# A change to a kernel

A Trainium2 kernel in raw Bass. Each change is traced through the code before it is run; then its result is given, and at the end why.

## The inputs

From the reference program:

~~~python
D_MODEL = 1024
BATCH = 1
SEQ = 512
DEPTH = 1
GLA_HEADS = 4
GLA_DK = 128
GLA_DV = 256
GLA_GATE_RANK = 16
GLA_GATE_NORM = 16.0
GLA_CHUNK = 64
SWA_HEADS = 16
SWA_KV_HEADS = 4
SWA_HEAD_DIM = 64
SWA_WINDOW = 128
SWA_BLOCK = 128
ROPE_THETA = 500000.0
ROPE_DIM = SWA_HEAD_DIM // 4
PEER_HEADS = 8
PEER_NKEYS = 128
PEER_EXPERTS = PEER_NKEYS * PEER_NKEYS
PEER_QDIM = 256
PEER_TOPK = 16
PEER_TOKEN_BLOCK = 128
NORM_EPS = 1e-6
GLA_KW = GLA_HEADS * GLA_DK
GLA_VW = GLA_HEADS * GLA_DV
SWA_QW = SWA_HEADS * SWA_HEAD_DIM
SWA_KVW = SWA_KV_HEADS * SWA_HEAD_DIM
IN_SPLITS = (GLA_KW, GLA_KW, GLA_VW, GLA_VW, GLA_GATE_RANK, SWA_QW, SWA_KVW, SWA_KVW, D_MODEL, D_MODEL)
IN_WIDTH = sum(IN_SPLITS)
IN_SPLIT_POINTS = tuple(int(v) for v in np.cumsum(IN_SPLITS)[:-1])
N_HEADS_A = 8
HEAD_DIM_A = 64
ROPE_DIM_A = HEAD_DIM_A // 4
NOPE_DIM_A = HEAD_DIM_A - ROPE_DIM_A
KV_RANK = 128
IDX_HEADS = 8
IDX_DIM = 32
IDX_ROPE_DIM = IDX_DIM // 4
TOPK_MAX = 256
N_HEADS_B = 8
def setup_inputs(seed=0):
    out = dict(first_inputs(seed))
    for name, value in second_inputs(seed + 1).items():
        if name != "x":
            out[name + "_2"] = value
    return out
def setup_inputs(seed=0):
    import zlib
    import numpy as np
    out = dict(_drawn_inputs(seed))
    spreads = {}
    factors = {'norm_mix_g': 3.385,
     'b_gk': 3.519,
     'gla_norm_g': 6.246,
     'q_norm_g': 8.0,
     'k_norm_g': 8.0,
     'attn_sinks': 64.0,
     'norm_ffn_g': 8.0,
     'w_peer_q': 3.375,
     'peer_sub_keys': 3.372,
     'peer_u': 3.667,
     'peer_v': 3.343,
     'g_mix_2': 3.458,
     'g_kv_2': 28.946,
     'g_out_a_2': 64.0,
     'g_out_b_2': 64.0,
     'g_ffn_2': 37.198}
    for name, (base, spread) in spreads.items():
        noise = np.random.default_rng([zlib.crc32(name.encode()), seed]).standard_normal(out[name].shape)
        drawn = base * np.exp(spread * noise) if base else spread * noise
        out[name] = jnp.asarray(drawn.astype(out[name].dtype))
    for name, factor in factors.items():
        out[name] = (out[name] * factor).astype(out[name].dtype)
    return out
~~~

## The kernel

This version passes the check below. Parts that the changes do not touch are left out, as marked.

~~~python
from contextlib import ExitStack
import numpy as np
import concourse.bass as bass
from concourse import mybir
F32 = mybir.dt.float32
F32R = mybir.dt.float32r
F16 = mybir.dt.float16
I32 = mybir.dt.int32
U32 = mybir.dt.uint32
ALU = mybir.AluOpType
ACT = mybir.ActivationFunctionType
AX = mybir.AxisListType
T, D = 512, 1024
NB = T // 128
NC = D // 128
EPS = 1e-6
NEG = -1e30
GONE = -3e38
# ... lines 19 to 22 left out
UNIT = 2048
ND = T - 128
GATE = 2.0 ** 15
def const_table():
    p = np.arange(128)
    cols, at = [], {}
# ... lines 29 to 56 left out
        self.sem, self.points, self.n = sem, points, 0
    def up(self, *names, by=1):
        self.n += by
        for name in names:
            self.points[name] = (self.sem, self.n)
        return by
    def now(self):
        return self.sem, self.n
class Waits:
    def __init__(self, engine):
        self.engine, self.seen = engine, {}
    def wait_ge(self, sem, value):
        if value > self.seen.get(id(sem), 0):
            self.engine.wait_ge(sem, value)
            self.seen[id(sem)] = value
# ... lines 72 to 76 left out
def build(nc, inp, out, at, gbuf, hbuf, xbuf, mod_d):
    with ExitStack() as ctx:
        ncst = sum(n for _, n in at.values())
        cst = ctx.enter_context(nc.sbuf_tensor("cst", [128, ncst], F32))
        Xt = ctx.enter_context(nc.sbuf_tensor("xres", [128, NB * D], F32))
        Hh = ctx.enter_context(nc.sbuf_tensor("ht_hi", [128, NC * T], F32R))
        Hl = ctx.enter_context(nc.sbuf_tensor("ht_lo", [128, NC * T], F32R))
        ring = ctx.enter_context(nc.sbuf_tensor("ring", [128, R * UNIT], F32))
        parts = ctx.enter_context(nc.sbuf_tensor("parts", [128, 2 * 2 * UNIT], F32R))
        SCR = 26632
# ... lines 87 to 92 stand in the diff
        def steps(name):
            if name not in all_steps:
                all_steps[name] = Steps(ctx.enter_context(nc.semaphore(name)), points)
            return all_steps[name]
        def at_point(*name):
            return points[name] if counted else points.get(name, (None, 0))
        counted = False
        P, A, V, G = steps("pe_done"), steps("act_done"), steps("dve_done"), steps("pool_done")
        dm_x = [steps(f"x_landed{b}") for b in range(NB)]
        dm_cst = steps("constants_landed")
        dm_slot = [steps(f"unit_landed{i}") for i in range(R)]
        dm_h = [steps(f"h_kept{i}") for i in range(2)]
# ... lines 105 to 111 stand in the diff
        def c(name):
            o, n = at[name]
            return cst[:, o:o + n]
        def at_(o, n):
            assert o + n <= SCR
            return scr[:, o:o + n]
# ... lines 118 to 120 left out
        def bc(ap, shape):
            return ap.broadcast_to(shape)
        def row(name):
            return inp[name] if len(inp[name].shape) == 1 else inp[name].rearrange("o d -> (o d)")
        X = Xt[:, :].rearrange("p (b d) -> p b d", b=NB)
# ... lines 126 to 128 left out
        one = c("one")
        bank_of, user, held, turn = {}, {}, set(), [0]
        def psum(key):
            b = bank_of.get(key, 0)
            return PSt[:, b * 512:(b + 1) * 512]
# ... lines 134 to 188 left out
        before = dict(zip(split_units[2:], split_units))
# ... lines 190 to 216 left out
        def cview(v, n):
            return v[:, 0:NC * n].rearrange("p (c n) -> p c n", c=NC)
# ... lines 219 to 222 left out
        def matmuls(e, ps, pairs, *names):
            n = len(pairs)
            for i, (l, r) in enumerate(pairs):
                ins = e.matmul(ps, l, r, start=(i == 0), stop=(i == n - 1))
# ... lines 227 to 240 left out
        def transposes(e, w, key, srcs, *names):
            ps = bank(w, key)
            for j, src in enumerate(srcs):
                ins = e.transpose(ps[:, j * 128:(j + 1) * 128], src, ident)
            ins.then_inc(P.sem, P.up(("ps", key), *names))
# ... lines 246 to 272 left out
        class Norm:
# ... lines 274 to 303 left out
            def dve(self, e, w):
                w.wait_ge(*at_point(*self.ready))
                w.wait_ge(*at_point("rstd", self.tag))
                for b in range(NB):
# ... lines 308 to 312 left out
                    ins = e.scalar_tensor_tensor(out=h, in0=X[:, b, :], scalar=self.ss[:, b:b + 1], in1=self.gain,
                                                 op0=ALU.mult, op1=ALU.mult)
                    if self.shift is not None:
                        ins.then_inc(V.sem, V.up())
                        w.wait_ge(*V.now())
                        ins = e.tensor_tensor(h, h, self.shift, ALU.add)
# ... lines 319 to 328 left out
        def sp_load_x(e, w):
            for b in range(NB):
                e.dma_start(X[:, b, :], inp["x"][0, b * 128:(b + 1) * 128, :]).then_inc(
                    dm_x[b].sem, dm_x[b].up(("x", b), by=16))
        def sp_row(e, name, dst, src):
            s = steps(name)
            e.dma_start(dst, src.partition_broadcast(128)).then_inc(s.sem, s.up((name,), by=16))
        def sp_small(e, name, dst, src):
            s = steps(name)
            e.dma_start(dst, src).then_inc(s.sem, s.up((name,), by=16))
# ... lines 339 to 341 left out
        QT, KT, BT, A1, A2, A3, A4 = [heads(2048 * i) for i in range(7)]
# ... lines 343 to 350 left out
        gn = at_(24720, 256)
# ... lines 352 to 406 stand in the diff
                V.sem, V.up(("free", key), ("mod_done", part)))
        def ada_turn(e, w):
            for part in range(2):
                w.wait_ge(*at_point("mod_done", part))
            ps = bank(w, ("modt",))
            e.transpose(ps[0:48, 0:128], md, ident).then_inc(P.sem, P.up(("ps", ("modt",))))
        U = number
        def gla_sp(e, w):
            w.wait_ge(*at_point("turned", "n1", NB - 1))
            w.wait_ge(*at_point("ht", "n1"))
            s = steps("gla_small_landed")
            e.dma_start(WK[0:16, :], flat2("w_gk2")).then_inc(s.sem, s.up(by=16))
            e.dma_start(WK[16:17, :], inp["b_gk"]).then_inc(s.sem, s.up(("gla_gate_weights",), by=16))
            sp_row(e, "gla_norm_gain", gn, row("gla_norm_g"))
            sp_small(e, "ada_bias", bd, inp["b_ada_2"])
            ada_load(e, w, 0)
# ... lines 423 to 436 stand in the diff
        def gla_pe(e, w):
# ... lines 438 to 440 left out
            for name in ("gq", "gk"):
                for s in range(2):
                    m = U[name, s]
# ... lines 444 to 450 stand in the diff
                    w.wait_ge(*at_point("gla_gate_weights"))
# ... lines 452 to 454 left out
            for s in range(4):
                m = U["gv", s]
# ... lines 457 to 475 stand in the diff
                transposes(e, w, ("ket", blk), [A4[:, j, blk * 128:(blk + 1) * 128] for j in range(4)])
            for blk in range(NB):
                ps = bank(w, ("att", blk))
                for h in range(4):
                    names = [("ps", ("att", blk))] if h == 3 else []
                    tk = slice(blk * 128, (blk + 1) * 128)
# ... lines 482 to 486 left out
            for blk in range(NB):
# ... lines 488 to 492 left out
                for half in range(2):
                    lo = half * 64
                    for h in range(4):
                        if (blk, half) != (0, 0):
                            w.wait_ge(*at_point("state", 2 * blk + half - 1, h))
                        e.matmul(PSt[lo:lo + 64, h * 512:h * 512 + 256], QT[:, h, blk * 128 + lo:blk * 128 + lo + 64],
                                 st[:, h, :], start=False, stop=True, skip_group_check=True).then_inc(
                                     P.sem, P.up(("ps", ("o", blk, h))))
                        take_bank(w, 4 + h, ("s", blk, half, h))
                        e.matmul(PSt[:, (4 + h) * 512:(4 + h) * 512 + 256], KE[lo:lo + 64, blk, h * 128:(h + 1) * 128],
                                 VV[lo:lo + 64, blk, h * 256:(h + 1) * 256], start=True, stop=True).then_inc(
                                     P.sem, P.up(("ps", ("s", blk, half, h)), ("scan_pe",)))
        AT = LA
        def gla_act(e, w):
            split_hi(e, w, U["gl", 0] + 1)
            for name, dst in (("gq", QT), ("gk", KT)):
# ... lines 509 to 511 left out
                if name == "gq":
                    for blk in range(NB):
# ... lines 514 to 523 stand in the diff
                    put_act(e, w, ("gv", s, blk), VV[:, blk, s * 256:(s + 1) * 256], psum(("gv", s, blk))[:, 0:256])
# ... lines 525 to 527 left out
            e.activation(A2, A1, ACT.Exp, scale=-1.0).then_inc(A.sem, A.up(("e2",)))
            w.wait_ge(*A.now())
            e.activation(A1, A1, ACT.Exp).then_inc(A.sem, A.up(("e1",)))
# ... lines 531 to 537 stand in the diff
                    put_act(e, w, ("gr", s, blk), X[:, blk, s * 256:(s + 1) * 256], psum(("gr", s, blk))[:, 0:256],
# ... lines 539 to 553 left out
        def gla_dve(e, w):
# ... lines 555 to 558 left out
            for name, dst in (("gq", QT), ("gk", KT)):
# ... lines 560 to 562 left out
                if name == "gq":
                    for blk in range(NB):
                        w.wait_ge(*at_point("la_log", blk))
# ... lines 566 to 578 left out
            e.tensor_tensor(ch(A1), ch(BT), bref, ALU.subtract).then_inc(V.sem, V.up(("b_ref",)))
# ... lines 580 to 584 left out
            e.scalar_tensor_tensor(out=A1, in0=QT, scalar=qscale, in1=A1, op0=ALU.mult, op1=ALU.mult).then_inc(V.sem, V.up())
            w.wait_ge(*V.now())
            w.wait_ge(*at_point("e3"))
# ... lines 588 to 597 stand in the diff
            for blk in range(NB):
                w.wait_ge(*at_point("ps", ("att", blk)))
                e.copy_predicated(AT[:, blk, :].rearrange("p (h t) -> p h t", h=4),
                                  bc(c("cmask").bitcast(I32).unsqueeze(1), [128, 4, 128]),
# ... lines 602 to 627 left out
                e.tensor_tensor(OA[:, blk, :], OA[:, blk, :], X[:, blk, :], ALU.mult).then_inc(V.sem, V.up(("oa",)))
# ... lines 629 to 635 left out
        ssq, ssk, gq, gk, snk, mrow1, nrow1, den1, es1 = [
# ... lines 637 to 648 left out
        def sliding_sp(e, w):
            w.wait_ge(*at_point("scan_pe"))
            w.wait_ge(*at_point("root", "gla"))
            s = steps("swa_small_landed")
# ... lines 653 to 660 stand in the diff
            if part < 2:
                m = U["ga", s]
                v = unit(w, m)
                cols_major(e, w, ("ga", s, j), v, j * 128, *([("used", m)] if j else []))
            else:
                m = U["wa", s]
# ... lines 667 to 673 left out
        def branch_act(e, w, f):
            s, part = f // 4, f % 4
# ... lines 676 to 679 left out
            if part < 2:
                if s:
                    w.wait_ge(*at_point("ma", s - 1, part))
                put_act(e, w, ("ga", s, part), SG[:, part, :], psum(("ga", s, part)), ("ga", s, part), func=ACT.Sigmoid)
        def branch_dve(e, w, f):
            s, part = f // 4, f % 4
            j = part % 2
            if part == 0:
                split_lo(e, w, U["ga", s] + 1)
# ... lines 689 to 694 stand in the diff
                    V.sem, V.up(("free", ("wa", s, j)), ("ma", s, j)))
# ... lines 696 to 704 left out
        def turn_a_pe(e, w):
            w.wait_ge(*at_point("oa"))
# ... lines 707 to 714 left out
        def sliding_pe(e, w):
            for s in range(6):
                m = U["sqkv", s]
# ... lines 718 to 720 left out
                if s == 0:
# ... lines 722 to 727 stand in the diff
            w.wait_ge(*at_point("kt2", 0))
            w.wait_ge(*at_point("kt2", 1))
            for n in range(NB):
                SSv, PT, L, k0 = span1(n)
                for g in range(6):
                    if g < 4:
                        for par in range(2):
                            ps = bank(w, ("lg", n, g, par))
                            for m in range(2):
                                h = 4 * g + par + 2 * m
                                names = [("ps", ("lg", n, g, par))] if m else []
                                matmuls(e, ps[:, m * L:(m + 1) * L],
# ... lines 740 to 745 stand in the diff
                            transposes(e, w, ("tp", n, g - 2, kt),
                                       [SSv[:, 4 * (g - 2) + j, kt * 128:(kt + 1) * 128] for j in range(4)], ("pt_pe", n))
                w.wait_ge(*at_point("pt", n))
                for g in range(4):
                    ps = bank(w, ("pv", n, g))
                    for par in range(2):
                        for kt in range(L // 128):
                            ins = e.matmul(
# ... lines 754 to 757 left out
                    ins.then_inc(P.sem, P.up(("ps", ("pv", n, g)), ("pv_pe", n)))
# ... lines 759 to 824 left out
        def sliding_dve(e, w):
# ... lines 826 to 846 left out
            for n in range(NB):
                SSv, PT, L, k0 = span1(n)
                for g in range(6):
                    if g < 4:
# ... lines 851 to 864 left out
                        w.wait_ge(*V.now())
# ... lines 866 to 871 stand in the diff
                        e.tensor_tensor(den1[:, hs], den1[:, hs], es1[:, hs], ALU.add).then_inc(V.sem, V.up())
# ... lines 873 to 875 left out
                        e.tensor_tensor(SSv[:, hs, :], SSv[:, hs, :], bc(den1[:, hs].unsqueeze(2), [128, 4, L]),
# ... lines 877 to 880 left out
        GT = at_(0, 4096).rearrange("p (c t) -> p c t", c=NC)
        OBh, OBl = [parts_at(6144 + 4096 * k, 4096).rearrange("p (c t) -> p c t", c=NC) for k in range(2)]
# ... lines 883 to 909 stand in the diff
                v = unit(w, m)
                for j in range(2):
                    ps = bank(w, ("wb", s, j))
# ... lines 913 to 926 stand in the diff
            w.wait_ge(*A.now())
            for k in range(4):
                cs = slice(2 * k, 2 * k + 2)
                e.activation(OBh[:, cs, :], OBT[:, cs, :], ACT.Copy).then_inc(A.sem, A.up(("ob_high", k)))
            for s in range(4):
                split_hi(e, w, U["gb", s] + 1)
# ... lines 933 to 988 left out
        def peer_order():
# ... lines 990 to 1013 left out
            chosen = False
            for tb in range(NB):
# ... lines 1016 to 1019 left out
                chosen = True
# ... lines 1021 to 1033 left out
        class Peer:
# ... lines 1035 to 1142 left out
            def fetch(self, e, w, g):
# ... lines 1144 to 1150 left out
                e.dma_start(self.GB[g % 3].rearrange("p b j t -> p (b j t)"), gbuf[g].rearrange("p b n -> p (b n)")).then_inc(
                    s.sem, s.up((self.tag, "g_landed", g), by=16))
# ... lines 1153 to 1157 left out
                e.dma_start(self.HB[g % 2].rearrange("p j t -> p (j t)"), hbuf[g]).then_inc(
                    s.sem, s.up((self.tag, "h_landed", g), by=16))
            def pe(self, e, w):
                tag, nq = self.tag, self.nq
                self.norm.pe(e, w)
                w.wait_ge(*at_point("ht", self.norm.tag))
                for s in range(nq // 2):
                    m = U[tag + "q", s]
# ... lines 1166 to 1174 stand in the diff
                if nq == 16:
                    mk = U["p1k", 0]
# ... lines 1177 to 1179 left out
                n = nq // 4
# ... lines 1181 to 1221 left out
            def down_pe(self, e, w):
                tag = self.tag
                for u in range(NU):
# ... lines 1225 to 1229 left out
                    for blk in range(1, NB):
                        for s in range(2):
# ... lines 1232 to 1237 left out
                            for k, (l, r) in enumerate(pairs):
                                ins = e.matmul(PSt[:, b * 512:(b + 1) * 512], l, r, start=(u == 0 and k == 0),
                                               stop=(u == NU - 1 and k == 5), skip_group_check=True)
                            if u == NU - 1:
                                ins.then_inc(P.sem, P.up(("ps", (tag, "y", b)), ("used", m)))
                            elif b == 7:
                                ins.then_inc(P.sem, P.up(("used", m), (tag, "down", u)))
            def act(self, e, w):
                tag, nq = self.tag, self.nq
                self.norm.act_root(e, w)
                self.norm.act(e, w)
                for s in range(nq // 2):
# ... lines 1250 to 1256 stand in the diff
                for tb in range(NB):
# ... lines 1258 to 1260 left out
                e.activation(self.iota_a, bc(c("iota")[:, 0:16].unsqueeze(2), [128, 16, 16]), ACT.Copy)
                e.activation(self.iota16, c("iota"), ACT.Copy).then_inc(
                    A.sem, A.up((tag, "iota4")))
                for kind, a, b, _ in order:
                    if kind == "up":
                        self.up_act(e, w, a, b)
                    if kind == "pick" and b == 15:
                        w.wait_ge(*self.pt("less_max", a))
                        GA = self.GA
                        e.activation(GA, GA, ACT.Exp).then_inc(A.sem, A.up((tag, "gate_exp", a)))
                    if kind == "turn" and a:
# ... lines 1272 to 1274 left out
                        for r in range(2):
                            src = psum(key)[:, 128 * r:128 * r + 128].rearrange("p (g t) -> p g t", t=8).unsqueeze(3)
                            e.activation(self.RT[:, gs, r, :, :], bc(src, [128, 16, 8, 2]), ACT.Copy).then_inc(
# ... lines 1278 to 1293 left out
            def spread_act(self, e, w, i):
                u = i // 4
                for g in range(2):
# ... lines 1297 to 1301 left out
                    e.activation(self.GS[u % 2][:, :, t0:t0 + 4].rearrange("p i t -> p t i"),
                                 psum(key).rearrange("p (t i) -> p t i", t=4), ACT.Copy, scale=1.0 / GATE).then_inc(
# ... lines 1304 to 1317 left out
            def dve(self, e, w):
                tag, nq = self.tag, self.nq
                self.norm.dve_root(e, w)
                self.norm.dve(e, w)
                for s in range(nq // 2):
# ... lines 1323 to 1330 stand in the diff
                    if kind == "up":
# ... lines 1332 to 1408 left out
            def places(self, e, w):
                P0, A0, A1, S1 = self.PD
# ... lines 1411 to 1432 left out
            def top16(self, e, w, i, n, src, work, vals, idx):
                w.wait_ge(*V.now())
                for g in range(n):
                    if i == 0:
                        ins = e.max(vals[:, g, 0:8], src[:, g, :])
                    if i == 1:
                        ins = e.max_index(idx[:, g, 0:8], vals[:, g, 0:8], src[:, g, :])
                    if i == 2:
                        ins = e.match_replace(work[:, g, :], vals[:, g, 0:8], src[:, g, :], GONE)
                    if i == 3:
                        ins = e.max(vals[:, g, 8:16], work[:, g, :])
                    if i == 4:
                        ins = e.max_index(idx[:, g, 8:16], vals[:, g, 8:16], work[:, g, :])
# ... lines 1446 to 1461 left out
            def add_row(self, e, w, k):
# ... lines 1463 to 1471 left out
                if k == 0 and self.gate is not None:
                    ins = e.tensor_scalar(x0, vr, wk, None, ALU.mult)
                else:
                    ins = e.scalar_tensor_tensor(out=x0, in0=vr, scalar=wk, in1=x0, op0=ALU.mult, op1=ALU.add)
# ... lines 1476 to 1534 left out
            def weigh_low(self, e, w, u):
                for j in range(2):
                    hv = self.HB[u // 2 % 2][:, (2 * u + j) % 4, :]
                    w.wait_ge(*self.pt("w_high", u, j))
                    e.tensor_tensor(self.Wp[u % 4][:, 1, j, :], hv, self.Wp[u % 4][:, 0, j, :].bitcast(F32),
# ... lines 1540 to 1555 stand in the diff
                for kind, a, b, _ in order:
# ... lines 1557 to 1570 left out
                if self.gate is not None:
                    for b in range(2, 8):
                        xv = X[:, b // 2, (b % 2) * 512:(b % 2) * 512 + 512]
                        w.wait_ge(*self.pt("yg", b))
                        e.tensor_tensor(xv, xv, at_(1024 + 512 * b, 512), ALU.add).then_inc(G.sem, G.up((tag, "x", b // 2)))
            def gather(self, e, w, name, table, rows, k):
                s = dm_rows[k % len(rows)]
                e.indirect_dma_start(rows[k % len(rows)], None, table,
                                     bass.IndirectOffsetOnAxis(ap=self.EID[:, k:k + 1], axis=0)).then_inc(
                                         s.sem, s.up((self.tag, name, k), by=16))
# ... lines 1581 to 1585 left out
        def sp_store_x(e, w):
            for b in range(NB):
                w.wait_ge(*at_point("p1", "x", b))
                e.dma_start(xbuf[b], X[:, b, :]).then_inc(dm_xs[b].sem, dm_xs[b].up(("x_stored", b), by=16))
# ... lines 1590 to 1600 left out
        WUK = at_(15360, 512).rearrange("p (j r) -> p j r", j=4)
# ... lines 1602 to 1610 stand in the diff
        AM = [None, at_(23552, 256), at_(23808, 384), at_(24192, 512)]
        QX = [Xt[:, 512 * h:512 * h + 512] for h in range(8)]
# ... lines 1613 to 1666 left out
        def mixers_pe(e, w):
# ... lines 1668 to 1702 left out
            for sb in range(NB):
                ins = e.matmul(ps[:, sb * 128:512], LF[:, sb, :], c("uo")[:, 0:512 - sb * 128],
                               start=(sb == 0), stop=(sb == NB - 1), skip_group_check=True)
            ins.then_inc(P.sem, P.up(("ps", "cum")))
# ... lines 1707 to 1770 left out
        def mixers_act(e, w):
# ... lines 1772 to 1810 left out
            for n in range(1, NB):
                L = 128 * (n + 1)
                for h in range(8):
# ... lines 1814 to 1817 left out
                    e.activation(RL[h % 2][:, 0:L], psum(k)[:, 0:L], ACT.Relu, scale=32.0 ** -0.5).then_inc(
# ... lines 1819 to 1831 left out
            for s in range(2):
                split_hi(e, w, U["qkvb", 4 + s] + 1)
# ... lines 1834 to 1840 stand in the diff
                    latent_act(e, w, i + 1)
# ... lines 1842 to 1846 left out
                if 0 <= i - 1 < COUNT:
# ... lines 1848 to 1853 stand in the diff
                if i < COUNT:
# ... lines 1855 to 1857 left out
                    for hh in range(4):
                        ins = e.activation(SS[:, hh, :], SS[:, hh, :], ACT.Exp, bias=nrow[r][:, hh:hh + 1],
                                           accum_out=den[r][:, hh:hh + 1])
                    ins.then_inc(A.sem, A.up(("exp2", i)))
# ... lines 1862 to 1901 left out
        def mixers_dve(e, w):
# ... lines 1903 to 1942 left out
            e.tensor_tensor(FZ, M2[:, :, 440:448], bc(fb.unsqueeze(1), [128, NB, 8]), ALU.add).then_inc(
# ... lines 1944 to 1952 left out
            for n in range(1, NB):
                L = 128 * (n + 1)
                tok = slice(n * 128, n * 128 + 128)
                for h in range(8):
                    w.wait_ge(*at_point("relu", n, h))
                    wt = IWS[:, n, h:h + 1]
                    if h == 0:
                        e.tensor_scalar(SCO[n], RL[0][:, 0:L], wt, None, ALU.mult).then_inc(V.sem, V.up(("summed", n, h)))
                    else:
                        w.wait_ge(*V.now())
                        e.scalar_tensor_tensor(out=SCO[n], in0=RL[h % 2][:, 0:L], scalar=wt, in1=SCO[n],
                                               op0=ALU.mult, op1=ALU.add).then_inc(V.sem, V.up(("summed", n, h)))
                w.wait_ge(*V.now())
# ... lines 1966 to 1972 stand in the diff
                    weights_dve(e, w, i)
                if 0 <= i - 1 < COUNT:
# ... lines 1975 to 1982 stand in the diff
                L = 128 * (n + 1)
                src = SCO[n] if k % 16 == 0 else SCW[:, 0:L]
                w.wait_ge(*V.now())
                e.max(m8, src).then_inc(V.sem, V.up())
                w.wait_ge(*V.now())
# ... lines 1988 to 1994 stand in the diff
            if i == 0:
# ... lines 1996 to 2182 left out
            peer2.dve(e, w)
            final_dve(e, w)
# ... lines 2185 to 2190 stand in the diff
        for program in (pe_program, act_program, dve_program, pool_program, sp_program):
            program(Counting())
# ... lines 2193 to 2214 left out
def _arrays(inputs):
# ... lines 2216 to 2224 left out
    sent["peer_sub_keys"] = np.ascontiguousarray(a["peer_sub_keys"][0].reshape(16, 128, 128).transpose(2, 0, 1))
    sent["peer_u"] = up_rows(a["peer_u"][0])
    sent["p1_rows_u"] = a["peer_u"][0]
# ... lines 2228 to 2234 stand in the diff
    sent["peer_keys1_2"] = np.ascontiguousarray(a["peer_keys1_2"][0].T)
    sent["peer_keys2_2"] = np.ascontiguousarray(a["peer_keys2_2"][0].T)
# ... lines 2237 to 2244 left out
def make(nc, sent, at):
    inp = {k: nc.dram_tensor(f"in_{k}", v.shape, mybir.dt.from_np(v.dtype), kind="ExternalInput").ap()
# ... lines 2247 to 2261 left out
~~~

## The check

Each version is built for the chip and then run in the instruction-level simulator with its race detector on. The run must end, and the outputs must be finite and agree with the reference within bounds. A version can fail by a data race, a semaphore race, a deadlock, NaN or inf, wrong values, a read of memory that it has not written, or a refusal by the build. The simulator fills memory that was never written with NaN and refuses most reads of bytes that still belong to an earlier tile.

## Change 1, to the kernel above

~~~diff
--- before.py
+++ after.py
@@ -87,6 +87,7 @@
         with nc.sbuf_tensor("scr_parts", [128, SCR], F32R) as scr_r:
             pass
         scr = ctx.enter_context(nc.sbuf_tensor("scr", [128, SCR], F32))
+        mod_t = ctx.enter_context(nc.sbuf_tensor("mod_t", [128, 96], F32))
         PSt = ctx.enter_context(nc.psum_tensor("ps", [128, 8 * 512], F32))
         points = {}
         all_steps = {}
@@ -105,7 +106,7 @@
         dm_g = [steps(f"g_stored{i}") for i in range(2)]
         dm_gl = [steps(f"g_landed{i}") for i in range(3)]
         dm_hl = [steps(f"h_landed{i}") for i in range(2)]
-        dm_mw = [steps(f"ada_landed{i}") for i in range(2)]
+        dm_mw = [steps(f"ada_landed{i}") for i in range(4)]
         dm_rows = [steps(f"rows_landed{i}") for i in range(5)]
         dm_xs = [steps(f"x_stored{b}") for b in range(NB)]
         dm_out = [steps(f"out_stored{b}") for b in range(NB)]
@@ -352,55 +353,67 @@
         OAT = at_(22016, 4096).rearrange("p (c t) -> p c t", c=NC)
         def ch(x):
             return x.rearrange("p h (n k) -> p (h n) k", k=64)
-        ADA = 24
-        ADA_PARTS = [(0, 9), (9, ADA)]
-        ada_in = [[Xt[:, 2048 * k:2048 * k + 2048] for k in range(2)], [at_(22016 + 2048 * k, 2048) for k in range(2)]]
-        ada_acc = [[at_(o + 256 * k, 256) for k in range(4)] for o in (24976, 15360)]
-        md, bd = at_(26112, 48), at_(26160, 48)
-        mrows = at_(26208, 128)
+        ADA, ADA_2, ADA_HALF = 30, 10, 18
         ct = at_(26624, 8)
-        def ada_part(s):
-            return int(s >= ADA_PARTS[1][0])
+        md, bd = mod_t[:, 0:48], mod_t[:, 48:96]
+        mrows = at_(15360, 128)
+        def ada_cols(s):
+            return range(2 * s, 2 * s + 2) if s < ADA_HALF else range(s + ADA_HALF, s + ADA_HALF + 1)
+        def ada_in(s):
+            if s < ADA_2:
+                return Xt[:, 2048 * (s % 2):2048 * (s % 2) + 2048]
+            if s < ADA_HALF:
+                return Xt[:, 2048 * ((s + 1) % 2):2048 * ((s + 1) % 2) + 2048]
+            return Xt[:, 2048 + 1024 * (s % 2):3072 + 1024 * (s % 2)]
+        def ada_acc(s):
+            if s < ADA_2:
+                return at_(24976 + 256 * (s % 4), 256)
+            if s < ADA_HALF:
+                return at_(26112 + 256 * (s % 2), 256)
+            return at_(26112 + 128 * ((s - ADA_HALF) % 4), 128)
         def ada_load(e, w, s):
-            a = ADA_PARTS[ada_part(s)][0]
-            k = (s - a) % 2
-            if s - a >= 2:
+            if ADA_2 <= s < ADA_2 + 2:
+                w.wait_ge(*at_point("oa"))
+            elif s in (ADA_HALF, ADA_HALF + 1):
+                w.wait_ge(*at_point("ada_sum", ADA_HALF - 2))
+            elif s >= 2:
                 w.wait_ge(*at_point("ada_sum", s - 2))
-            e.dma_start(ada_in[ada_part(s)][k], inp["w_ada_2"][s]).then_inc(dm_mw[k].sem, dm_mw[k].up(("ada", s), by=16))
+            cols = ada_cols(s)
+            k = s % 2 + (2 if s >= ADA_HALF else 0)
+            e.dma_start(ada_in(s).rearrange("p (h n) -> p h n", n=1024),
+                        inp["w_ada_2"][cols[0]:cols[-1] + 1].rearrange("h p n -> p h n")).then_inc(
+                            dm_mw[k].sem, dm_mw[k].up(("ada", s), by=16))
         def ada_pool(e, w, s):
-            part = ada_part(s)
-            a = ADA_PARTS[part][0]
-            x = ada_in[part][(s - a) % 2]
+            x = ada_in(s).rearrange("p (h n) -> p h n", n=1024)
+            h = len(ada_cols(s))
             w.wait_ge(*at_point("c_act"))
             w.wait_ge(*at_point("ada", s))
-            e.tensor_tensor(cview(x, 256), cview(x, 256), bc(ct.unsqueeze(2), [128, NC, 256]), ALU.mult).then_inc(G.sem, G.up())
-            for n in (1024, 512):
+            v = x.rearrange("p h (c n) -> p h c n", c=NC)
+            e.tensor_tensor(v, v, bc(ct.unsqueeze(1).unsqueeze(3), [128, h, NC, 128]), ALU.mult).then_inc(G.sem, G.up())
+            for n in (512, 256):
                 w.wait_ge(*G.now())
-                e.tensor_tensor(x[:, 0:n], x[:, 0:n], x[:, n:2 * n], ALU.add).then_inc(G.sem, G.up())
+                e.tensor_tensor(x[:, :, 0:n], x[:, :, 0:n], x[:, :, n:2 * n], ALU.add).then_inc(G.sem, G.up())
             w.wait_ge(*G.now())
-            if s - a >= 4:
-                w.wait_ge(*at_point("ada_read", s - 4))
-            e.tensor_tensor(ada_acc[part][(s - a) % 4], x[:, 0:256], x[:, 256:512], ALU.add).then_inc(
-                G.sem, G.up(("ada_sum", s)))
+            read = {10: None, 11: None, 18: 16, 19: 16, 20: 17, 21: 17}.get(s, s - (4 if s < 10 or s > 21 else 2))
+            if read is not None and read >= 0:
+                w.wait_ge(*at_point("ada_read", read))
+            e.tensor_tensor(ada_acc(s).rearrange("p (h n) -> p h n", n=128), x[:, :, 0:128], x[:, :, 128:256],
+                            ALU.add).then_inc(G.sem, G.up(("ada_sum", s)))
         def ada_pe(e, w, s):
-            part = ada_part(s)
-            a, b = ADA_PARTS[part]
-            key = ("mods", part)
-            if s == a:
+            key = ("mods", int(s >= ADA_2))
+            if s in (0, ADA_2):
                 bank(w, key)
                 held.add(bank_of[key])
             w.wait_ge(*at_point("ada_sum", s))
-            acc = ada_acc[part][(s - a) % 4]
-            e.matmul(psum(key)[:, 2 * s:2 * s + 1], acc[:, 0:128], one, start=True, stop=True)
-            names = [("ps", key)] if s == b - 1 else []
-            e.matmul(psum(key)[:, 2 * s + 1:2 * s + 2], acc[:, 128:256], one, start=True, stop=True).then_inc(
-                P.sem, P.up(("ada_read", s), *names))
-            if s == b - 1:
+            for j, n in enumerate(ada_cols(s)):
+                ins = e.matmul(psum(key)[:, n:n + 1], ada_acc(s)[:, 128 * j:128 * j + 128], one, start=True, stop=True)
+            last = s in (ADA_2 - 1, ADA - 1)
+            ins.then_inc(P.sem, P.up(("ada_read", s), *([("ps", key)] if last else [])))
+            if last:
                 held.discard(bank_of[key])
         def ada_dve(e, w, part):
-            a, b = ADA_PARTS[part]
             key = ("mods", part)
-            cols = slice(2 * a, 2 * b)
+            cols = slice(2 * ADA_2, 48) if part else slice(0, 2 * ADA_2)
             w.wait_ge(*at_point("ps", key))
             w.wait_ge(*at_point("ada_bias"))
             e.tensor_tensor(md[:, cols], psum(key)[:, cols], bd[:, cols], ALU.add).then_inc(
@@ -423,14 +436,14 @@
             ada_load(e, w, 1)
             for m in range(U["gl", 0], U["sqkv", 0]):
                 load(e, w, m + R + 1)
-                if U["gq", 0] <= m < U["gv", 3]:
+                if U["gq", 0] <= m <= U["gv", 3]:
                     ada_load(e, w, 2 + m - U["gq", 0])
         def gla_pool(e, w):
             w.wait_ge(*at_point("turned", "n1", NB - 1))
             w.wait_ge(*at_point("ht", "n1"))
             e.memset(GL[0:17, :], 1.0).then_inc(G.sem, G.up(("gl_ones",)))
             e.memset(st, 0.0).then_inc(G.sem, G.up(("state_zero",)))
-            for s in range(*ADA_PARTS[0]):
+            for s in range(ADA_2):
                 ada_pool(e, w, s)
             w.wait_ge(*at_point("bt_done"))
             e.memset(LA, 0.0).then_inc(G.sem, G.up(("att_zero",)))
@@ -444,7 +457,7 @@
                     v = unit(w, m)
                     cols_major(e, w, (name, s, 0), v, 0)
                     cols_major(e, w, (name, s, 1), v, 128, ("used", m))
-                    for i in {("gq", 1): (0, 1), ("gk", 0): (2,), ("gk", 1): (3,)}.get((name, s), ()):
+                    for i in {("gk", 0): (0, 1, 2), ("gk", 1): (3,)}.get((name, s), ()):
                         ada_pe(e, w, i)
                 if name == "gq":
                     w.wait_ge(*at_point("gl_copied"))
@@ -457,19 +470,19 @@
                 v = unit(w, m)
                 for blk in range(NB):
                     rows_major(e, w, ("gv", s, blk), v, 256, blk, *([("used", m)] if blk == NB - 1 else []))
-                for i in ((4,), (5,), (6,), (7,))[s]:
-                    ada_pe(e, w, i)
+                ada_pe(e, w, 4 + s)
             w.wait_ge(*at_point("la", NB - 1))
             for h in range(4):
                 ps = bank(w, ("bt", h))
                 for blk in range(NB):
                     names = [("ps", ("bt", h)), ("bt_done",)] if blk == NB - 1 else []
                     matmuls(e, ps[:, blk * 128:(blk + 1) * 128], [(LA[:, blk, h * 128:(h + 1) * 128], c("u64"))], *names)
-            ada_pe(e, w, 8)
             for s in range(4):
                 m = U["gr", s]
                 v = unit(w, m)
                 for blk in range(NB):
+                    if (s, blk) in ((0, 1), (0, 2)):
+                        ada_pe(e, w, 7 + blk)
                     rows_major(e, w, ("gr", s, blk), v, 256, blk, *([("used", m)] if blk == NB - 1 else []))
             w.wait_ge(*at_point("k_end"))
             for blk in range(NB):
@@ -514,10 +527,11 @@
                         t1 = A1[:, blk, :]
                         w.wait_ge(*at_point("ps", ("la", blk)))
                         e.activation(t1, psum(("la", blk)), ACT.Abs).then_inc(A.sem, A.up())
-                        w.wait_ge(*A.now())
-                        e.activation(t1, t1, ACT.Exp, scale=-1.0).then_inc(A.sem, A.up())
-                        w.wait_ge(*A.now())
-                        e.activation(t1, t1, ACT.Ln, bias=one).then_inc(A.sem, A.up(("la_log", blk)))
+                    w.wait_ge(*A.now())
+                    e.activation(A1, A1, ACT.Exp, scale=-1.0).then_inc(A.sem, A.up())
+                    w.wait_ge(*A.now())
+                    for blk in range(NB):
+                        e.activation(A1[:, blk, :], A1[:, blk, :], ACT.Ln, bias=one).then_inc(A.sem, A.up(("la_log", blk)))
             for s in range(4):
                 split_hi(e, w, U["gv", s] + 1)
                 for blk in (0, 2):
@@ -531,7 +545,7 @@
             e.activation(A3, BT, ACT.Exp).then_inc(A.sem, A.up(("e3",)))
             w.wait_ge(*at_point("b_last"))
             e.activation(A4, A4, ACT.Exp).then_inc(A.sem, A.up(("e4",)))
-            w.wait_ge(*at_point("ada_sum", ADA_PARTS[0][1] - 1))
+            w.wait_ge(*at_point("ada_sum", ADA_2 - 1))
             for s in range(4):
                 split_hi(e, w, U["gr", s] + 1)
                 for blk in range(NB):
@@ -588,10 +602,9 @@
             e.scalar_tensor_tensor(out=QT, in0=QT, scalar=qscale, in1=A3, op0=ALU.mult, op1=ALU.mult).then_inc(V.sem, V.up())
             w.wait_ge(*at_point("e4"))
             e.tensor_tensor(A4, KT, A4, ALU.mult).then_inc(V.sem, V.up(("k_end",)))
+            ada_dve(e, w, 0)
             for s in range(4):
                 split_lo(e, w, U["gr", s] + 1)
-                if s == 0:
-                    ada_dve(e, w, 0)
             for blk in (1, 3):
                 put_dve(e, w, ("ket", blk), KE[:, blk, :], psum(("ket", blk)), ("ket", blk))
             w.wait_ge(*at_point("att_zero"))
@@ -653,8 +666,18 @@
             e.dma_start(gq, row("q_norm_g").partition_broadcast(128)).then_inc(s.sem, s.up(by=16))
             e.dma_start(gk, row("k_norm_g").partition_broadcast(128)).then_inc(s.sem, s.up(by=16))
             e.dma_start(snk, row("attn_sinks").partition_broadcast(128)).then_inc(s.sem, s.up(("swa_small",), by=16))
+            ada_load(e, w, 10)
+            ada_load(e, w, 11)
+            behind = {U["ga", 0]: (22, 23), U["wa", 0]: range(24, 30)}
+            for s in range(6):
+                behind[U["sqkv", s]] = (12 + s,) if s < 5 else range(17, 22)
             for m in range(U["sqkv", 0], U["gb", 0]):
                 load(e, w, m + R + 1)
+                for s in behind.get(m, ()):
+                    ada_load(e, w, s)
+        def sliding_pool(e, w):
+            for s in range(ADA_2, ADA):
+                ada_pool(e, w, s)
         def branch_pe(e, w, f):
             s, part = f // 4, f % 4
             j = part % 2
@@ -689,6 +712,7 @@
             if part == 2:
                 split_lo(e, w, U["wa", s] + 1)
             if part >= 2:
+                w.wait_ge(*at_point("ada_sum", ADA - 1 if s >= 2 else ADA_HALF - 1))
                 w.wait_ge(*at_point("ps", ("wa", s, j)))
                 w.wait_ge(*at_point("ga", s, j))
                 e.tensor_tensor(MA[:, 2 * s + j, :], psum(("wa", s, j)), SG[:, j, :], ALU.mult).then_inc(
@@ -722,6 +746,8 @@
                     turn_a_pe(e, w)
                 if s >= 2:
                     turn_q_pe(e, w, s - 2)
+                for i in ((), (10,), (11, 12), (13,), (14,), (15,))[s]:
+                    ada_pe(e, w, i)
             w.wait_ge(*at_point("k_doubled"))
             for blk in range(NB):
                 transposes(e, w, ("tk", blk), [KD[:, blk, j * 128:(j + 1) * 128] for j in range(4)])
@@ -740,6 +766,9 @@
                                         [(QT2[par * 64:par * 64 + 64, h // 2, n * 128:(n + 1) * 128],
                                           KT2[par * 64:par * 64 + 64, h // 4, k0:k0 + L])], *names)
                         branch_pe(e, w, 4 * n + g)
+                    for i in {(0, 1): (16,), (0, 4): (17,), (1, 0): (18, 19), (1, 1): (20, 21), (1, 2): (22, 23), (1, 3): (24,),
+                              (1, 4): (25,), (1, 5): (26, 27), (2, 1): (28, 29)}.get((n, g), ()):
+                        ada_pe(e, w, i)
                     if g > 1:
                         w.wait_ge(*at_point("weights", n, g - 2))
                         for kt in range(L // 128):
@@ -866,6 +895,8 @@
                         e.tensor_tensor(es1[:, hs], snk[:, hs], mrow1[:, hs], ALU.subtract)
                         e.tensor_scalar(nrow1[:, hs], mrow1[:, hs], -1.0, None, ALU.mult).then_inc(V.sem, V.up(("neg", n, g)))
                         branch_dve(e, w, 4 * n + g)
+                        if (n, g) == (2, 2):
+                            ada_dve(e, w, 1)
                     if 0 < g <= 4:
                         hs = slice(4 * g - 4, 4 * g)
                         w.wait_ge(*at_point("exp", n, g - 1))
@@ -883,27 +914,20 @@
         def sp_join(e, w):
             w.wait_ge(*at_point("pv_pe", NB - 1))
             sp_row(e, "ffn_gain", at_(14336, D), row("norm_ffn_g"))
-            ada_load(e, w, 9)
-            ada_load(e, w, 10)
             for m in range(U["gb", 0], U["wo", 0]):
                 load(e, w, m + R + 1)
-                ada_load(e, w, 11 + m - U["gb", 0])
             w.wait_ge(*at_point("merged"))
             for b in range(NB):
                 e.dma_start(X[:, b, :], inp["x"][0, b * 128:(b + 1) * 128, :]).then_inc(
                     dm_x[b].sem, dm_x[b].up(("x2", b), by=16))
             for m in range(U["wo", 0], U["p1q", 0]):
                 load(e, w, m + R + 1)
-                ada_load(e, w, 11 + m - U["gb", 0])
-            ada_load(e, w, 23)
         def join_pe(e, w):
             for s in range(4):
                 m = U["gb", s]
                 v = unit(w, m)
                 cols_major(e, w, ("gb", s, 0), v, 0)
                 cols_major(e, w, ("gb", s, 1), v, 128, ("used", m))
-                for i in ((), (9, 10), (11,), (12,))[s]:
-                    ada_pe(e, w, i)
             w.wait_ge(*at_point("ob_low"))
             for s in range(4):
                 m = U["wb", s]
@@ -913,14 +937,12 @@
                     matmuls(e, ps, [x for cc in range(NC) for x in three(
                         v[0][:, cc, j * 128:(j + 1) * 128], v[1][:, cc, j * 128:(j + 1) * 128],
                         OBh[:, cc, :], OBl[:, cc, :])], ("ps", ("wb", s, j)), *([("used", m)] if j else []))
-                ada_pe(e, w, 13 + s)
             w.wait_ge(*at_point("merged"))
             for s in range(4):
                 m = U["wo", s]
                 v = unit(w, m)
                 for blk in range(NB):
                     rows_major(e, w, ("wo", s, blk), v, 256, blk, *([("used", m)] if blk == NB - 1 else []))
-                ada_pe(e, w, 17 + s)
         def join_act(e, w):
             w.wait_ge(*at_point("pv_pe", NB - 1))
             w.wait_ge(*at_point("swa", "dve"))
@@ -1166,9 +1188,7 @@
                     v = unit(w, m)
                     cols_major(e, w, (tag, "qp", 2 * s), v, 0)
                     cols_major(e, w, (tag, "qp", 2 * s + 1), v, 128, ("used", m))
-                    if nq == 16 and s < 3:
-                        ada_pe(e, w, 21 + s)
-                    if nq == 16 and s == 6:
+                    if nq == 16 and s == 5:
                         ada_turn(e, w)
                 w.wait_ge(*self.pt("qp_out", 0))
                 w.wait_ge(*self.pt("qp_out", 1))
@@ -1250,7 +1270,7 @@
                     split_hi(e, w, U[tag + "q", s] + 1)
                     put_act(e, w, (tag, "qp", 2 * s), self.QP[:, :, 2 * s, :],
                             psum((tag, "qp", 2 * s)).rearrange("p (b t) -> p b t", b=NB), (tag, "qp_out", 0))
-                    if nq == 16 and s == 7:
+                    if nq == 16 and s == 6:
                         put_act(e, w, ("modt",), mrows[0:48, :], psum(("modt",))[0:48, 0:128], ("mod_rows",))
                 if nq == 16:
                     split_hi(e, w, U["p1k", 0] + 1)
@@ -1323,8 +1343,6 @@
                     split_lo(e, w, U[tag + "q", s] + 1)
                     put_dve(e, w, (tag, "qp", 2 * s + 1), self.QP[:, :, 2 * s + 1, :],
                             psum((tag, "qp", 2 * s + 1)).rearrange("p (b t) -> p b t", b=NB), (tag, "qp_out", 1))
-                    if nq == 16 and s == 2:
-                        ada_dve(e, w, 1)
                 if nq == 16:
                     split_lo(e, w, U["p1k", 0] + 1)
                 for kind, a, b, _ in order:
@@ -1540,16 +1558,9 @@
                                     ALU.subtract).then_inc(V.sem, V.up((self.tag, "weighed", u)))
             def pool(self, e, w):
                 tag = self.tag
-                if self.nq == 16:
-                    for s in range(9, 22):
-                        ada_pool(e, w, s)
                 w.wait_ge(*at_point("row", self.norm.tag, 0))
                 w.wait_ge(*self.pt("x_saved"))
                 e.tensor_copy(X[:, 0, :], self.norm.hb[0]).then_inc(G.sem, G.up(("row_kept", self.norm.tag)))
-                if self.nq == 16:
-                    for s in range(22, ADA):
-                        ada_pool(e, w, s)
-                    w.wait_ge(*at_point("mod"))
                 if self.nq == 8:
                     w.wait_ge(*at_point("ht", self.norm.tag))
                     e.memset(self.kd, 0.0).then_inc(G.sem, G.up((tag, "keys_zero")))
@@ -1602,9 +1613,9 @@
         WUV = at_(15872, 512)
         MIX = at_(16384, 4096).rearrange("p (b n) -> p b n", b=NB)
         VB = MIX[:, :, 512:1024]
-        SCO = [None, at_(4096, 256), at_(4352, 384), at_(4736, 512)]
-        SCW = at_(5248, 512)
-        RL = [at_(5760, 512), at_(6272, 512)]
+        SCO = [None, at_(4096, 256), at_(4352, 384), at_(5120, 512)]
+        SCW = at_(5632, 512)
+        RL = [at_(6144, 512), at_(7296, 512)]
         LF = at_(6784, 512).rearrange("p (b n) -> p b n", b=NB)
         QL = [at_(20480 + 512 * k, 512).rearrange("p (h t) -> p h t", h=4) for k in range(2)]
         IKZ = at_(21504, 2048).rearrange("p (r t) -> p r t", r=4)
@@ -1834,7 +1845,7 @@
                 for blk in range(NB):
                     put_act(e, w, ("vb", s, blk), VB[:, blk, 256 * s:256 * s + 256], psum(("vb", s, blk))[:, 0:256])
             put_act(e, w, "cum", CUM, psum("cum"), ("cum",))
-            w.wait_ge(*at_point("chosen"))
+            w.wait_ge(*at_point("chosen", 2))
             latent_act(e, w, 0)
             for i in range(COUNT + 3):
                 if i + 1 < COUNT and turns[i + 1][0]:
@@ -1848,6 +1859,8 @@
                     _, n, g, L, SS, PT = span2(i - 1)
                     if i >= 3:
                         w.wait_ge(*at_point("ps", ("av", i - 3)))
+                    if n >= 2:
+                        w.wait_ge(*at_point("chosen", 3))
                     for kt in range(n + 1):
                         k = ("wt", i - 1, kt)
                         put_act(e, w, k, PT[:, kt, :, :], psum(k).rearrange("p (h q) -> p h q", h=4), ("pt2", i - 1))
@@ -1966,7 +1979,7 @@
                 e.tensor_tensor(SCO[n][:, tok], SCO[n][:, tok], c("causal")[:, 384:512], ALU.add).then_inc(V.sem, V.up())
             for s in range(6):
                 split_lo(e, w, U["qkvb", s] + 1)
-                best_dve(e, w, 8 * s, 8 * s + 8)
+                best_dve(e, w, 7 * s, 7 * s + 7)
             w.wait_ge(*at_point("cum"))
             for i in range(COUNT + 3):
                 if i < COUNT:
@@ -1975,8 +1988,11 @@
                     divided_dve(e, w, i - 1)
                 if i < COUNT:
                     exponents_dve(e, w, i)
+                if i < 4:
+                    best_dve(e, w, *SOUGHT[i])
                 if i < 8:
                     decay_dve(e, w, i)
+        SOUGHT = [(42, 44), (44, 46), (46, 47), (47, 48)]
         def best_dve(e, w, k0, k1):
             for k in range(k0, k1):
                 n = 1 + k // 16
@@ -1988,7 +2004,7 @@
                 e.match_replace(SCW[:, 0:L], m8, src, GONE).then_inc(V.sem, V.up())
                 if k % 16 == 15:
                     w.wait_ge(*V.now())
-                    e.tensor_scalar(AM[n], SCW[:, 0:L], -2e38, NEG, ALU.is_gt, ALU.mult).then_inc(V.sem, V.up(("chosen",)))
+                    e.tensor_scalar(AM[n], SCW[:, 0:L], -2e38, NEG, ALU.is_gt, ALU.mult).then_inc(V.sem, V.up(("chosen", n)))
         def weights_dve(e, w, i):
             sparse, n, g, L, SS, PT = span2(i)
             mask = (AM[n] if n else c("causal")[:, 384:512]) if sparse else c("causal")[:, 512 - L:512]
@@ -2185,6 +2201,7 @@
         def pool_program(e):
             w = Waits(e)
             gla_pool(e, w)
+            sliding_pool(e, w)
             peer1.pool(e, w)
             mixers_pool(e, w)
             peer2.pool(e, w)
@@ -2228,7 +2245,7 @@
     sent["w_in_2"] = a["w_in_2"][0]
     sent["c_2"] = np.ascontiguousarray(a["c_2"].reshape(NC, 128).T)
     sent["w_ada_2"] = np.ascontiguousarray(
-        a["w_ada_2"][0].reshape(NC, 128, 24, 256).transpose(2, 1, 0, 3)).reshape(24, 128, UNIT)
+        a["w_ada_2"][0].reshape(NC, 128, 48, 128).transpose(2, 1, 0, 3)).reshape(48, 128, 1024)
     sent["b_ada_2"] = np.ascontiguousarray(a["b_ada_2"][0].reshape(48, 128).T)
     sent["positions_2"] = np.ascontiguousarray(a["positions_2"].reshape(NB, 128).T)
     sent["w_uk_2"] = np.ascontiguousarray(a["w_uk_2"][0].transpose(1, 2, 0))
~~~

### Trace

1. Hunks in order.
 - Adds `mod_t` [128, 96] F32 in SBUF.
 - `dm_mw` grows to 4 semaphores.
 - The ada pieces become 30. Pieces 0-9 and 10-17 are two 128-column groups wide, and 18-29 are one. Inputs are in Xt, accumulators at 24976 and 26112, `mrows` at 15360, `md` and `bd` in `mod_t`.
 - GLA handles 10 pieces instead of 9, with moved `ada_pe` calls and `ada_dve(0)`.
 - The log chain becomes one Exp over all of A1.
 - Sliding gets the loads, Pool work, matmuls and `ada_dve(1)`, plus a wait before MA.
 - Join and peer1 lose their ada work, and the Pool wait on `"mod"` goes. `ada_turn` and its copy move one step earlier.
 - SCO[3], SCW and RL move. The search over k becomes 7 per unit plus `SOUGHT`, and `chosen` is split by n.
 - The host layout of `w_ada_2` becomes [48, 128, 1024].

2. Columns. `ada_cols(0)` is 0-1, `ada_cols(9)` is 18-19, `ada_cols(17)` is 34-35, `ada_cols(18)` is 36 and `ada_cols(29)` is 47. All 48 appear once. `ada_dve` takes 0:20 then 20:48, matching `ADA_2` = 10, so no unwritten PSUM column is read. Each matmul has start and stop set and writes one column, so clearing the bank's bits loses no data: the Trainium skill's PSUM page says only bits are cleared.

3. Operands. The product has free dims [h, 8, 128], and `ct` is broadcast with steps 0, 1, 0. That is three free dims on Pool, all in SBUF. The halvings go 1024 to 512 to 256, then the last add gives 128 per group. No PSUM operand reaches Pool.

4. Input buffers. Piece 8 uses Xt 0:2048, 9 uses 2048:4096, 10 uses 2048:4096, 11 uses 0:2048, 16 uses 2048:4096 and 17 uses 0:2048. Pieces 18 and 19 use 2048:3072 and 3072:4096. Loads 10 and 11 wait on `"oa"`, the last DVE read of X in GLA. ACT's `gr` writes into X come after `ada_sum` 9, so pieces 8 and 9 are also done. Loads 18 and 19 wait on `ada_sum` 16, the last user of the upper half, and piece 17 sits in the lower half.

5. Could two loads share a semaphore in flight? Load 12 waits on `ada_sum` 10 and load 20 on `ada_sum` 18. Loads 18 and 19 have fresh semaphores 2 and 3, so they cannot mix with 16 and 17. Loads 10 and 11 follow 8 and 9 through `"oa"`. At most one load per semaphore is open.

6. Accumulators. Pieces 10-17 alternate 26112 and 26368. 12 waits on read 10, and 17 on read 15. 18 and 19 fill piece 16's bytes and wait on read 16; 20 and 21 fill piece 17's and wait on read 17. From 22 on, the wait is on s-4. Every reuse follows its read.

7. GLA order. `m` runs gq0 to gv3, which is 8 units, so loads 2-9 are issued. Pool 9 needs read 5, given by PE at gv1. PE does 8 and 9 at gr (0,1) and (0,2). ACT's wait on `ada_sum` 9 needs load 9, which follows the ring load; the split of gr0 is issued by ACT at gv3, ahead of that wait. `ada_dve(0)` waits on PE in gr 0, whose unit was already split. No cycle.

8. Sliding, first trips. PE s=1 needs piece 10, loaded after `"oa"`, which `turn_a_pe` already waited for at s=0. s=2 does 11 and 12; Pool 12 needs read 10 from s=1. s=5 does 15; Pool 15 needs read 13 from s=3.

9. Sliding, middle. SP holds at load 20 for `ada_sum` 18, which needs read 16 at PE (0,1), and at 22 for `ada_sum` 20, which needs read 17 at (0,4). DVE at (0,2) waits on `ada_sum` 17, which needs read 15. None needs the ring load behind SP, provided wa0 was loaded R+1 ahead.

10. Sliding, last. Load 24 needs read 18 at (1,0); load 28 needs read 22 and load 29 needs read 23, both at (1,2). PE in n=1 uses ga1 and wa1, and the load placed before piece 24 is wa0+R+1, beyond both with R at least 2. DVE at (2,2) waits on `ada_sum` 29, whose read 25 is at (1,4). It ends.

11. Can the freed bank of `("mods", 1)` deadlock? It is released at PE (2,1), while its free comes from DVE at (2,2), after that step's logits. If one of PE's next three allocations took it, a cycle would form. Supposing rotation over the seven other banks: sqkv 2-5 gives 16, q turns 16, k turns 4, n=0 20, n=1 24, (2,0)-(2,1) 6. That is 86, or 2 modulo 7, so the bank returns on the sixth allocation, in (2,3). DVE (2,2) precedes that. The allocator is left out, so this is an estimate.

12. MA. Eight rows of 512 match Xt's 4096 if MA lies there, and the waits (`ADA_HALF - 1` for s<2, `ADA - 1` for s>=2) agree: rows 0-3 free after 17, rows 4-7 after 29. MA's definition is left out.

13. Bytes 26112-26624. OAT ends at 26112 and `ct` starts at 26624. `md`, `bd` and `mrows` leave. The old gap 26336-26624 has no printed owner; the sliding small arrays' offsets are left out, so an overlap cannot be shown.

14. `mrows` at 15360 lies in the old second accumulators, which lived into peer1. Its ACT write at s=6 follows `ada_turn` at s=5. The removed `"mod"` wait protected something from Pool; whether a later write reaches 15360 before the store is on left-out lines. `mod_t` adds 384 bytes, small.

15. Log chain. The Abs writes are followed by a wait on `A.now()`, then Exp over all of A1, another wait, and four Ln on separate blocks. DVE still waits on `la_log`.

16. Mixers. 6×7 = 42 and `SOUGHT` covers 42-47. `chosen` 2 falls at k=31, inside the split loop; `chosen` 3 falls at DVE i=3. ACT waits on it for n>=2; with n rising from 0 over the turns, that is past i=3, so DVE is not held. SCO[3] 5120-5632, SCW -6144, RL[0] -6656, LF 6784-7296 and RL[1] 7296-7808 do not overlap one another. What else uses 7296 is left out.

17. Weighing. No printed line gives a fault. The riskiest new access is piece 10-29's input in Xt beside MA, closed by the `"oa"` wait and the `ada_sum` wait before MA. The main remaining risk is a race over 26336-26624 or 15360. A pass is the likelier forecast.

Verdict before the run: it passes the check (chance of passing: 66 in 100).

### Result

The version passed the check. It also gave the right result on a Trainium2 chip.

## Why change 1 passed

A near version failed with a semaphore race:

~~~text
SemaphoreRace: Pool (I-30721) waits for semaphore $121 ada_landed1 >= 144, which can be met by SP (I-144) (incremented it to 144) and also by SP (I-147) (incremented it to 160): on hardware the wait may pass after either.
~~~

From that version to this one:

~~~diff
--- before.py
+++ after.py
@@ -107,5 +107,5 @@
         dm_gl = [steps(f"g_landed{i}") for i in range(3)]
         dm_hl = [steps(f"h_landed{i}") for i in range(2)]
-        dm_mw = [steps(f"ada_landed{i}") for i in range(2)]
+        dm_mw = [steps(f"ada_landed{i}") for i in range(4)]
         dm_rows = [steps(f"rows_landed{i}") for i in range(5)]
         dm_xs = [steps(f"x_stored{b}") for b in range(NB)]
@@ -380,7 +380,8 @@
                 w.wait_ge(*at_point("ada_sum", s - 2))
             cols = ada_cols(s)
+            k = s % 2 + (2 if s >= ADA_HALF else 0)
             e.dma_start(ada_in(s).rearrange("p (h n) -> p h n", n=1024),
                         inp["w_ada_2"][cols[0]:cols[-1] + 1].rearrange("h p n -> p h n")).then_inc(
-                            dm_mw[s % 2].sem, dm_mw[s % 2].up(("ada", s), by=16))
+                            dm_mw[k].sem, dm_mw[k].up(("ada", s), by=16))
         def ada_pool(e, w, s):
             x = ada_in(s).rearrange("p (h n) -> p h n", n=1024)
~~~

The easiest place to break is the hand-over from two-group loads to one-group loads. `ada_load` lets loads 18 and 19 start after `("ada_sum", ADA_HALF - 2)`, which is piece 16. Piece 17 sits in Xt 0:2048, and loads 18 and 19 write 2048:4096, so the data do not clash. Load 17 may therefore still be in flight when load 19 is issued.

The line that keeps this right is `k = s % 2 + (2 if s >= ADA_HALF else 0)`, with four semaphores in `dm_mw`. Load 17 counts on `ada_landed1` and load 19 on `ada_landed3`.

The near version used `dm_mw[s % 2]` with two. Odd pieces 1 to 17 are nine loads, so piece 17 is the wait for 9 × 16 = 144, and load 19 raises the same semaphore to 160. Those are the two values in the message: Pool's wait for 144 can be met by either increment. Even pieces escaped, because load 18 waits on piece 16, the previous load on its semaphore.

The rule is in the message, and the Trainium skill's DMA page agrees: two DMAs in flight sharing one semaphore can fill each other's count, so each in-flight slot that is waited for separately needs its own.

Elsewhere the chain holds: load 12 waits on sum 10, load 20 on 18, and loads 10 and 11 on `"oa"`.

The trace in hindsight. Step 5 decided it: loads 18 and 19 get "fresh semaphores 2 and 3", so they cannot mix with 16 and 17, and at most one load per semaphore is open. The recount agrees. Step 17 ranked Xt beside MA as the riskiest access, whereas the near version's fault was the semaphore sharing of loads 17 and 19. Step 10's bound on the ring rests on unit order and R, step 11 on an assumed bank rotation, step 12 on an unprinted MA, and steps 13, 14 and 16 on left-out owners of 26336-26624, 15360 and 7296. The pass settles those doubts for the simulated run, and the chip run also gave the right result.

To carry over. When a load's start condition is loosened so that it no longer waits for the previous load on its semaphore, check each semaphore's successive increments at the boundary and, where the earlier load's wait does not count it, give the overlapping load another semaphore, even if its buffer is disjoint.
